# A change to a kernel

A Trainium2 kernel in Tile. Each change is traced through the code before it is run; then its result is given, and at the end why.

## The inputs

From the reference program:

~~~python
D_MODEL = 2048
BATCH = 1
SEQ = 256
DEPTH = 2
N_MIXERS = 2
N_MLA_LAYERS = (DEPTH + 1) // 2
N_SSM_LAYERS = DEPTH // 2
D_FF = 4 * D_MODEL
RMS_EPS = 1e-6
MLA_HEADS = 16
QK_NOPE_DIM = 128
QK_ROPE_DIM = 64
QK_HEAD_DIM = QK_NOPE_DIM + QK_ROPE_DIM
V_HEAD_DIM = 128
Q_LORA_RANK = 512
KV_LORA_RANK = 512
MLA_IN_DIM = Q_LORA_RANK + KV_LORA_RANK + QK_ROPE_DIM
ROPE_THETA = 10000.0
Q_BLOCK = 128
SSM_EXPAND = 2
SSM_D_INNER = SSM_EXPAND * D_MODEL
SSM_HEAD_DIM = 64
SSM_HEADS = SSM_D_INNER // SSM_HEAD_DIM
SSM_GROUPS = 8
SSM_HEADS_PER_GROUP = SSM_HEADS // SSM_GROUPS
SSM_STATE = 128
SSM_CONV_WIDTH = 4
SSM_CHUNK = 256
SSM_CONV_DIM = SSM_D_INNER + 2 * SSM_GROUPS * SSM_STATE
SSM_IN_DIM = SSM_D_INNER + SSM_CONV_DIM + SSM_HEADS
kernel_name = "hybrid_mla_mamba2_sqrelu_trunk"
~~~

The reference program's inputs, by name, type and shape:

~~~text
x: float32 [1, 256, 2048]
positions: int32 [1, 256]
mix_norm_g: float32 [2, 2048]
mlp_norm_g: float32 [2, 2048]
mlp_w_in: float32 [2, 2048, 8192]
mlp_w_out: float32 [2, 8192, 2048]
mla_w_in: float32 [1, 2048, 1088]
mla_q_norm_g: float32 [1, 512]
mla_w_uq: float32 [1, 512, 3072]
mla_kv_norm_g: float32 [1, 512]
mla_w_ukv: float32 [1, 512, 4096]
mla_qk_norm_q: float32 [1, 192]
mla_qk_norm_k: float32 [1, 192]
mla_w_o: float32 [1, 2048, 2048]
ssm_w_in: float32 [1, 2048, 10304]
ssm_conv_w: float32 [1, 4, 6144]
ssm_conv_b: float32 [1, 6144]
ssm_dt_bias: float32 [1, 64]
ssm_a_log: float32 [1, 64]
ssm_d: float32 [1, 64]
ssm_norm_g: float32 [1, 4096]
ssm_w_out: float32 [1, 4096, 2048]
~~~

## The kernel

This version passes the check below. Parts that the changes do not touch are left out, as marked.

~~~python
import math
from contextlib import ExitStack, nullcontext
import numpy as np
import concourse.bacc as bacc
import concourse.bass as bass
import concourse.tile as tile
from concourse import bass_utils, mybir
F32 = mybir.dt.float32
F32R = mybir.dt.float32r
I32 = mybir.dt.int32
AF = mybir.ActivationFunctionType
ALU = mybir.AluOpType
AX = mybir.AxisListType
PSUM = bass.MemoryType.PSUM
P = 128
S = 256
# ... lines 17 to 20 left out
UNITS = 8
# ... lines 22 to 28 left out
def inv_two_pi_parts():
# ... lines 30 to 32 left out
    for _ in range(5):
        e = math.floor(math.log2(float(rest)))
        step = Fraction(2) ** (e - 11)
        part = (rest / step).__floor__() * step
# ... lines 37 to 41 left out
        self.key, self.nk, self.n, self.loads, self.make = key, nk, n, loads, make
class Load:
    def __init__(self, pool, src):
        self.pool, self.src, self.tile = pool, src, None
class Flow:
# ... lines 47 to 63 left out
    def halves(self, raw, n, step=None):
        nc = self.nc
        h = self.pools["wh"].tile([P, 1024], F32R, tag="wh", name=f"wh{self.done}")
        lo = self.pools["wl"].tile([P, 1024], F32R, tag="wl", name=f"wl{self.done}")
# ... lines 68 to 72 left out
    def narrow_halves(self, raw):
        nc = self.nc
        out = []
        for q, p in enumerate(("wh", "wl")):
# ... lines 77 to 79 left out
            nc.scalar.activation(v[:, :, 0], w, AF.Copy)
            nc.vector.tensor_tensor(v[:, :, 1], w, v[:, :, 0].bitcast(F32), ALU.subtract)
            out.append(t)
# ... lines 83 to 88 left out
    def next(self, key):
        j, u = self.at, self.units[self.at]
        assert u.key == key, (u.key, key)
        self.load(j + 1 + self.ahead[0])
        self.convert(j + 1 + self.ahead[1])
        self.at += 1
        return u, self.split.pop(j)
    def more(self, key):
        return self.at < len(self.units) and self.units[self.at].key == key
    def piece(self, key):
        while True:
            u, (h, lo) = self.next(key)
            n = u.nk * u.n
            end = not self.more(key)
            yield (u.nk, h[:, :n].rearrange("p (k n) -> p k n", k=u.nk),
                   lo[:, :n].rearrange("p (k n) -> p k n", k=u.nk), end)
            if end:
                return
def classical(key, src, nk=4, n=512):
    def units(flow):
        out = []
        if n == 64:
            ld = Load("raw", src)
            return [Unit(key, nk, n, [ld], lambda: flow.narrow_halves(ld.tile))]
        for k in range(0, nk, 2):
            ld = Load("raw", src[:, k * n:(k + 2) * n])
            first = key == ("ain", "q", 0)
            out.append(Unit(key, 2, n, [ld], lambda ld=ld, f=first: flow.halves(ld.tile, 2 * n, 512 if f else None)))
        return out
    return units
def part(key, src):
    def units(flow):
        ld = Load("raw", src)
        return [Unit(key, 2, 512, [ld], lambda: flow.halves(ld.tile, 1024))]
    return units
def seven(layer, p, src):
    state = {}
    def quarter(d, i, j):
        return src[2 * i + d // 2, 2 * p + j][:, (d % 2) * 1024:(d % 2) * 1024 + 1024]
    def unit(flow, name, d):
        nc = flow.nc
        st = state.setdefault(d, {})
        add = lambda out, a, b: nc.vector.tensor_tensor(st[out].tile, st[a].tile, st[b].tile, ALU.add)
        halves = lambda q: flow.halves(st[q].tile, 1024)
        def make():
            if name == "N7":
# ... lines 135 to 139 left out
            if name == "N5" and d not in LATE5:
                add("b12", "b11", "b12")
                return halves("b12")
            if name == "N6":
# ... lines 144 to 147 left out
            return halves({"M1": "b11", "N4": "b11", "N5": "b12"}.get(name, name))
# ... lines 149 to 151 left out
        loads = {"M1": lambda: [load("b11", "rx", (0, 0))],
                 "N7": lambda: [load("b12", B12, (0, 1)), load("b22", "raw", (1, 1))],
                 "M2": lambda: [load("M2", "raw", (1, 0))], "N3": lambda: [load("N3", "raw", (1, 1))]}
        return Unit(("s", layer, p, name, d), 2, 512, loads.get(name, list)(), make)
    return unit
class Trunk:
    def __init__(self, tc, ctx, d, out):
        self.tc, self.nc, self.d, self.out = tc, tc.nc, d, out
        nc = self.nc
        pool = lambda name, bufs, **kw: ctx.enter_context(tc.tile_pool(name=name, bufs=bufs, **kw))
# ... lines 162 to 168 stand in the diff
        self.wp = {"raw": pool("raw", 6), "wh": pool("wh", 4), "wl": pool("wl", 4)}
        self.acc = pool("acc", 4, space=PSUM)
        self.sm = pool("sm", 2, space=PSUM)
        self.yp = pool("yp", 2, space=PSUM)
# ... lines 173 to 175 left out
    def name(self, s):
        self.uid += 1
        return f"{s}_{self.uid}"
    def later(self, n, fn):
        self.queue.append([n, fn])
# ... lines 181 to 195 left out
    def scratch(self):
        return self.s2.tile([P, 512], F32, tag="s2", name=self.name("s2"))
    def acc_tile(self):
        return self.acc.tile([P, 512], F32, tag="acc", name=self.name("acc"))
    def bank(self, wide=True):
        if wide == "acc":
            return self.acc_tile()
        self.nsm += 1
        if wide and self.nsm % 2:
            return self.yp.tile([P, 512], F32, tag="yp", name=self.name("yp"))
# ... lines 206 to 211 stand in the diff
        nc.vector.tensor_scalar(v, ssq, 1.0 / width, eps, ALU.mult, ALU.add)
        self.pow = nc.gpsimd.tensor_tensor(r, v, self.mhalf[:, :n], ALU.pow)
        return r
# ... lines 215 to 219 left out
    def square_sum(self, src, acc, scale=1.0):
        n = src.shape[-1]
        junk = self.scratch()
        self.nc.scalar.activation(junk[:, :n], src, AF.Square, scale=scale, accum_out=acc)
    def split_out(self, h, lo, src):
        self.nc.scalar.activation(h, src, AF.Copy)
        self.nc.vector.tensor_tensor(lo, src, h.bitcast(F32), ALU.subtract)
    def transposes(self, src, h, lo, t, wide=True):
        sl = slice(t * P, (t + 1) * P)
        self.transposed(src, h[:, :, sl], lo[:, :, sl], wide)
    def transposed(self, src, h, lo, wide=True):
        b = self.bank(wide)
        for j in range(4):
            self.nc.tensor.transpose(b[:, j * P:(j + 1) * P], src[:, j * P:(j + 1) * P], self.ident)
        self.split_out(h, lo, b.rearrange("p (k n) -> p k n", k=4))
    def block(self, keys, lhs, n=512, accs=None, first=True, last=True, mid=None):
        nc = self.nc
        if accs is None:
            accs = [self.acc_tile() for _ in range(2)]
        kt = 0
        for ik, key in enumerate(keys):
            for nk, wh, wl, end in self.flow.piece(key):
                en = last and ik == len(keys) - 1 and end
                for q in range(nk):
                    for t in range(2):
                        ah, al = lhs(kt + q, t)
                        nc.tensor.matmul(accs[t][:, :n], ah, wh[:, q, :], start=first and kt + q == 0, stop=False)
                        nc.tensor.matmul(accs[t][:, :n], al, wh[:, q, :], start=False, stop=False)
                for q in range(nk):
                    for t in range(2):
                        nc.tensor.matmul(accs[t][:, :n], lhs(kt + q, t)[0], wl[:, q, :], start=False, stop=en and q == nk - 1)
                kt += nk
# ... lines 252 to 255 left out
    def narrow_block(self, key, tiles, then, lag=1):
        nc = self.nc
        w = [t.rearrange("p (k n) -> p k n", n=P) for t in self.flow.next(key)[1]]
# ... lines 259 to 265 stand in the diff
        def fold():
            b = self.bank(False)
            for t in range(2):
                nc.tensor.matmul(b[:, t * 64:(t + 1) * 64], s[:, t * P:(t + 1) * P], self.cst[:, C_SEL:C_SEL + 64],
                                 start=True, stop=True)
            then(b)
        self.later(lag, fold)
# ... lines 273 to 285 stand in the diff
        t = self.gb.tile([P, 512], F32, tag="gb", name=self.name("gb"))
        self.nc.sync.dma_start(t, src)
        return t
# ... lines 289 to 305 stand in the diff
            nc.vector.tensor_tensor(xg, x, g, ALU.mult)
            self.square_sum(x, self.nx_ssq[:, t * 4 + nb:t * 4 + nb + 1])
            self.later(0, lambda h=h, lo=lo, xg=xg: self.transposed(xg, h, lo, wide))
    def boundary_end(self):
        self.xT = self.nx
        self.set_rstd(self.nx_ssq)
    def set_rstd(self, ssq):
        tot = self.stat(2)
        self.nc.vector.tensor_reduce(tot, ssq.rearrange("p (t n) -> p t n", t=2), AX.X, ALU.add)
        r = self.rsqrt(tot, 2, D)
        keep = self.rs_pool[self.phase % 2]
# ... lines 317 to 328 stand in the diff
        cst = self.c.tile([P, C_END], F32, name="cst")
        self.cst = cst
        self.ident = cst[:, C_ID:C_ID + P]
# ... lines 332 to 334 left out
        bank = self.sm.tile([P, 512], F32, tag="sm", name="warmed")
        for _ in range(WARM):
            nc.tensor.matmul(bank, warm[:, :P], warm, start=True, stop=True)
        nc.gpsimd.memset(self.mhalf, -0.5)
        nc.scalar.dma_start(cst[:, C_G0:C_GQ], d["cst"][:, C_G0:C_GQ])
        nc.scalar.activation(self.stat(1), self.mhalf[:, :1], AF.Copy)
        raws = [self.ktile(self.k4, F32) for _ in range(4)]
        parts = [(0, slice(k, k + 1)) for k in range(4)] + [(1, slice(0, 2)), (1, slice(2, 4)), (2, slice(0, 4)), (3, slice(0, 4))]
        def some_x():
            j, k = parts.pop(0)
            nc.sync.dma_start(raws[j][:, k], d["xT"][j][:, k])
        self.flow.load(2, ((0, 512), (512, 1024)), some_x)
        for u in range(3, 7):
            some_x()
# ... lines 349 to 359 stand in the diff
                    nc.vector.tensor_scalar(h[:, k], raws[j][:, k], g, None, ALU.mult)
                else:
                    nc.scalar.activation(h[:, k], raws[j][:, k], AF.Copy, scale=g)
                nc.vector.scalar_tensor_tensor(lo[:, k], raws[j][:, k], g, h[:, k].bitcast(F32), ALU.mult, ALU.subtract)
        split_x(0, (0,))
        self.flow.convert(1)
        split_x(0, (1, 2))
        self.flow.convert(2)
        split_x(0, (3,))
        self.flow.load(7)
# ... lines 370 to 384 left out
    def mlp(self, layer, gain):
        with ExitStack() as ctx:
            mp = ctx.enter_context(self.tc.tile_pool(name="mlp", bufs=1, reuse_waits="tile"))
            for name, n in (("rx", 4), ("ry", 1)):
                self.flow.pools[name] = ctx.enter_context(self.tc.tile_pool(name=name, bufs=n, reuse_waits="tile"))
            self.flow.ahead = (4, 3)
            self.mlp_body(mp, layer, gain)
# ... lines 392 to 408 stand in the diff
        def one():
# ... lines 410 to 424 stand in the diff
        xa, rs = self.xT, self.rs
        us = {}
        def hidden(r, pp, j, t):
            nc.scalar.activation(r, r, AF.Square)
            if (pp, j) not in us:
# ... lines 430 to 445 stand in the diff
        def when(us, fn):
            due.append((at[0] + us, fn))
        def move(us):
            at[0] += us
            for e in [e for e in due if e[0] <= at[0]]:
                due.remove(e)
                e[1]()
        def turn(r, p, j, t, us):
            fn = hidden(r, p, j, t)
            at[1] = max(at[0] + us, at[1] + TR_GAP)
            due.append((at[1], lambda: fn(False)))
        def pair_of_banks(pool):
            return [pool.tile([P, 512], F32, tag=pool.name, name=self.name(pool.name)) for _ in range(2)]
        def products(accs, key, lhs, kt, first, last):
            u, (h, lo) = self.flow.next(key)
            for q in range(2):
                k = 2 * kt + q
                wh, wl = h[:, q * 512:(q + 1) * 512], lo[:, q * 512:(q + 1) * 512]
                for t, b in enumerate(accs):
                    ah, al = lhs(k, t)
                    nc.tensor.matmul(b, ah, wh, start=first and q == 0, stop=False)
                    nc.tensor.matmul(b, ah, wl, start=False, stop=False)
                    nc.tensor.matmul(b, al, wh, start=False, stop=last and q == 1)
        sub = lambda o, a, b: nc.vector.tensor_tensor(o, a, b, ALU.subtract)
        plus = lambda o, a, b: nc.vector.tensor_tensor(o, a, b, ALU.add)
        def relu_in_place(r, t):
            nc.scalar.activation(r, r, AF.Relu, scale=rs[t])
            return r
        def after(name, p):
            if name == "M1":
                v["m1"] = self.scratch()
                nc.scalar.activation(v["m1"], bank["M1"], AF.Copy)
            elif name in ("N5", "N6"):
                v[name] = p
                if v.get("N5") != p or v.get("N6") != p:
                    return
                w, c, e = (self.scratch() for _ in range(3))
                sub(w, bank["N6"], v["m1"])
                plus(c, bank["N5"], w)
                plus(w, bank["N7"], w)
                plus(e, bank["N7"], c)
                v["w"], v["c"] = w, c
                turn(relu_in_place(e, 1), p, 1, 1, TR[0])
            elif name == "N4":
                sub(v["w"], bank["N4"], v["w"])
                turn(relu_in_place(v["w"], 1), p, 0, 1, TR[1])
            elif name == "M2":
                plus(v["m1"], bank["M2"], v["m1"])
                turn(relu_in_place(v["m1"], 0), p, 0, 0, TR[2])
            elif name == "N3":
                plus(v["c"], bank["N3"], v["c"])
                turn(relu_in_place(v["c"], 0), p, 1, 0, TR[3])
        tokens = plan()
        inside = False
        when(5, steps[0])
        when(10, steps[1])
        for tok in tokens:
            key = (tok[0], layer) + tok[1:]
            if tok[0] == "s":
                _, p, name, d = tok
                if not inside:
                    inside = True
                    self.flow.ahead = (6, 3)
                if count.setdefault(name, 0) % 4 == 0:
# ... lines 510 to 530 stand in the diff
            else:
                _, p, nb, o = tok
                if o == 0:
# ... lines 534 to 540 stand in the diff
        if gain is not None:
            self.boundary_begin(gain)
        for nb in range(4):
            keys = [("mo", layer, 7, nb, q) for q in range(2)]
            if gain is None and nb == 3:
# ... lines 546 to 548 left out
            if gain is not None:
# ... lines 550 to 553 left out
        if gain is not None:
            self.boundary_end()
    def result(self, t, nb, cols, acc):
        x = self.x[t][nb][:, cols]
        self.nc.vector.tensor_tensor(x, acc[:, cols], x, ALU.add)
        self.nc.sync.dma_start(self.out[t * P:(t + 1) * P, nb * 512 + cols.start:nb * 512 + cols.stop], x)
    def last_block(self, keys, lhs):
        units = [(wh, wl) for key in keys for nk, wh, wl, end in self.flow.piece(key)]
        for t, cols in ((0, slice(0, 512)), (1, slice(0, 256)), (1, slice(256, 512))):
            acc = self.acc_tile()
            for i, (wh, wl) in enumerate(units):
                for q in range(2):
                    ah, al = lhs(2 * i + q, t)
                    for a, w in ((ah, wh), (al, wh), (ah, wl)):
                        self.nc.tensor.matmul(acc[:, cols], a, w[:, q, cols], start=i + q == 0 and w is wh and a is ah,
                                              stop=i == len(units) - 1 and q == 1 and w is wl)
            self.result(t, 3, cols, acc)
    def rope_tables(self, mp):
        nc = self.nc
        self.cc = mp.tile([P, 4, 64], F32, name="cc")
        self.ss = mp.tile([P, 4, 64], F32, name="ss")
        posf = self.stat(2)
        nc.vector.tensor_copy(posf, self.pos)
        ang = mp.tile([P, 2, 2, 32], F32, name="ang")
        inv = self.cst[:, C_INV:C_INV + 32]
        raw = mp.tile([P, 2, 32], F32, name="angr")
        for t in range(2):
            nc.vector.tensor_scalar(raw[:, t], inv, posf[:, t:t + 1], None, ALU.mult)
        hi = mp.tile([P, 2, 32], F32R, name="angh")
# ... lines 583 to 586 left out
        tot = mp.tile([P, 128], F32, name="angs")
        pr = mp.tile([P, 128], F32, name="angp")
        rd = mp.tile([P, 128], F32, name="angq")
# ... lines 590 to 608 left out
        self.later(3, lambda: self.rope_trig(mp, f, pr))
    def rope_trig(self, mp, f, pr):
# ... lines 611 to 613 left out
        with self.tc.issue_after(self.flow.last.ins):
            nc.scalar.activation(sn, f, AF.Sin, scale=2 * math.pi)
            nc.scalar.activation(cs, f, AF.Sin, scale=math.pi)
# ... lines 617 to 637 left out
    def latent(self, accs, gain, tiles, wide=True):
# ... lines 639 to 647 left out
        for t in range(2):
            cn = self.scratch()
            nc.vector.scalar_tensor_tensor(cn, accs[t], r2[:, t:t + 1], g, ALU.mult, ALU.mult)
            fns.append(lambda t=t, cn=cn: self.transposes(cn, tiles[0], tiles[1], t, wide))
        return fns
    def mla(self, gain):
        nc, d = self.nc, self.d
        with ExitStack() as ctx:
            mp = ctx.enter_context(self.tc.tile_pool(name="mla", bufs=1, reuse_waits="tile"))
            self.mla_body(mp, gain)
    def mla_body(self, mp, gain):
        nc, d = self.nc, self.d
        cq = [mp.tile([P, 4, 256], F32R, name=f"cq{i}") for i in range(2)]
        ckv = [mp.tile([P, 4, 256], F32R, name=f"ckv{i}") for i in range(2)]
        mk = mp.tile([P, 256], F32, name="mk")
        def setup():
            nc.gpsimd.memset(mk[:, 0:P], 0.0)
            nc.gpsimd.tensor_copy(mk[:, P:256], self.cst[:, C_MQ:C_MQ + P])
            self.rope_tables(mp)
        self.later(2, setup)
        xT = self.from_tiles(self.xT)
        accs = self.block([("ain", "q", q) for q in range(4)], xT)
        for fn in self.latent(accs, d["qg"], cq):
            self.later(3, fn)
        kro = mp.tile([P, 2, 64], F32, name="kro")
        krss = mp.tile([P, 4], F32, name="krss")
        kraw = mp.tile([P, 2, 64], F32, name="kraw")
        eps4 = mp.tile([P, 4], F32, name="eps4")
        nc.gpsimd.memset(eps4, EPS)
        def k_rope(b):
            for t in range(2):
                nc.vector.tensor_scalar(kraw[:, t], b[:, t * 64:(t + 1) * 64], self.rs[t], None, ALU.mult)
# ... lines 680 to 683 left out
        self.narrow_block(("ain", "r", 0), self.xT, k_rope, 3)
        accs = self.block([("ain", "c", q) for q in range(4)], xT)
        lat = self.latent(accs, d["kvg"], ckv, False)
        self.rope(mp, kro.unsqueeze(2))
# ... lines 688 to 690 left out
        oT = [(self.ktile(self.k4), self.ktile(self.k4)) for _ in range(4)]
        U = [dict() for _ in range(UNITS)]
        def s0q(u, accs=None, mid=None):
            U[u]["q"] = self.block([("uq", u)], cqT, n=384, accs=accs, mid=mid)
        def q_stats(u):
            accs = U[u]["q"]
# ... lines 697 to 700 left out
            U[u]["qr"] = self.root(ssq, eps4, 4)
        def q_norm(u):
            accs, r = U[u]["q"], U[u]["qr"]
            qn = mp.tile([P, 2, 2 * HD], F32, tag="qn", name=f"qn{u}", bufs=2)
# ... lines 705 to 710 left out
            U[u]["qn"] = qn
        def q_rope(u, ins=None):
            with self.tc.issue_after(ins) if ins else nullcontext():
                self.rope(mp, U[u]["qn"][:, :, 256:384].rearrange("p t (h f) -> p t h f", h=2))
        def s0kv(u, mid=None):
            accs = self.block([("ukv", u)], ckvT, mid=mid)
            v = mp.tile([P, 2, 2, P], F32, tag="v", name=f"v{u}", bufs=3)
# ... lines 718 to 721 left out
            for t in range(2):
                nc.scalar.activation(v[:, t].rearrange("p h f -> p (h f)"), accs[t][:, 256:512], AF.Copy)
            U[u]["kv"], U[u]["kr"], U[u]["v"] = accs, self.root(ssq, krss, 4), v
        def k_norm(u):
            accs, r = U[u]["kv"], U[u]["kr"]
            kn = mp.tile([P, 2, 2 * HD], F32, tag="kn", name=f"kn{u}", bufs=2)
            for t in range(2):
                for h in range(2):
                    rc = r[:, 2 * t + h:2 * t + h + 1]
                    nc.vector.scalar_tensor_tensor(kn[:, t, h * P:(h + 1) * P], accs[t][:, h * P:(h + 1) * P], rc, gk[:, 0:P],
                                                   ALU.mult, ALU.mult)
                    nc.scalar.activation(kn[:, t, 256 + h * 64:320 + h * 64], kro[:, t], AF.Copy, scale=rc)
# ... lines 734 to 740 stand in the diff
            for i in range(2):
                b = self.bank()
                parts = 2 - i
                for j in range(parts):
                    for t in range(2):
                        o = j * 256 + t * P
                        k = (2 * i + j) * P
                        nc.tensor.transpose(b[:, o:o + P], src[:, t, k:k + P], self.ident)
                v = b[:, :parts * 256].rearrange("p (k n) -> p k n", k=parts)
                if i and name == "q":
                    for h in range(2):
                        r = slice(64 * h, 64 * h + 64)
                        nc.scalar.activation(dst[r, 2 + h], b[r, 0:256], AF.Copy)
                elif (i == 0) == (name == "q"):
                    nc.vector.tensor_copy(dst[:, 2 * i:2 * i + parts], v)
                else:
                    nc.scalar.activation(dst[:, 2 * i:2 * i + parts], v, AF.Copy)
# ... lines 758 to 764 stand in the diff
                b = self.bank()
                q0, q1 = qT[:, h], qT[:, 2 + h]
                k0, k1 = kT[:, h], kT[:, 2]
# ... lines 768 to 775 left out
                for i, (a, z) in enumerate(spans):
                    j = 2 * h + i
                    v = p[:, h * 384 + a:h * 384 + z]
                    nc.scalar.activation(v, v, AF.Exp, bias=nm[:, j:j + 1], scale=SCALE, accum_out=sm[:, j:j + 1])
                nc.vector.reciprocal(rc[:, 2 * h:2 * h + 2], sm[:, 2 * h:2 * h + 2])
                for i, (a, z) in enumerate(spans):
                    j = 2 * h + i
                    nc.vector.tensor_scalar(p[:, h * 384 + a:h * 384 + z], p[:, h * 384 + a:h * 384 + z], rc[:, j:j + 1],
                                            None, ALU.mult)
# ... lines 785 to 791 stand in the diff
                    nc.tensor.transpose(b[:, i * P:(i + 1) * P], p[:, h * 384 + i * P:h * 384 + (i + 1) * P], self.ident)
                if h == 0:
                    nc.vector.tensor_copy(pT[:, 0:384], b[:, 0:384])
                else:
                    nc.scalar.activation(pT[:, 384:768], b[:, 0:384], AF.Copy)
            U[u]["pT"] = pT
        def s4(u):
            pT, v = U[u]["pT"], U[u]["v"]
            b = self.bank()
            for h in range(2):
                o = h * 256
                nc.tensor.matmul(b[:, o:o + 256], v[:, 0, h], pT[:, h * 384:h * 384 + 256], start=True, stop=False)
                nc.tensor.matmul(b[:, o + P:o + 256], v[:, 1, h], pT[:, h * 384 + 256:h * 384 + 384], start=False, stop=True)
            h, lo = oT[u // 2]
            k = (u % 2) * 2
            self.split_out(h[:, k:k + 2], lo[:, k:k + 2], b.rearrange("p (k n) -> p k n", k=2))
            U[u].clear()
        lhs = self.from_tiles(oT)
        wo = lambda nb, qs: [("wo", q, nb) for q in qs]
        def wob(nb, q, accs=None):
            return self.block(wo(nb, [q]), self.from_tiles(oT, 4 * q), accs=accs, first=q == 0, last=q == 3)
        s0q(0)
        s0q(1, [self.yp.tile([P, 512], F32, tag="yp", name=self.name("yp")) for _ in range(2)],
            lambda: [fn() for fn in lat])
# ... lines 816 to 820 left out
        for u in range(UNITS):
# ... lines 822 to 826 left out
            if u >= 1:
                s1(u - 1, "k")
# ... lines 829 to 836 left out
                s2(u - 1)
            if u >= 2:
                s4(u - 2)
# ... lines 840 to 846 stand in the diff
        wob(0, 1, a0)
        s4(UNITS - 2)
        s2(UNITS - 1)
# ... lines 850 to 858 left out
        for nb in (2, 3):
            self.finalize(nb, self.block(wo(nb, range(4)), lhs))
        self.boundary_end()
    def ssm(self, gain):
        with ExitStack() as ctx:
            sp = ctx.enter_context(self.tc.tile_pool(name="ssm", bufs=1, reuse_waits="tile"))
            dp = ctx.enter_context(self.tc.tile_pool(name="cum", bufs=1, space=bass.MemoryType.DRAM))
            self.ssm_body(sp, dp, gain)
    def ssm_body(self, sp, dp, gain):
        nc, d, cst = self.nc, self.d, self.cst
        xT = self.from_tiles(self.xT)
        rs, rsh = self.rs, self.rsh
        rs2 = self.rs_pool[(self.phase - 1) % 2][:, 0:2]
# ... lines 872 to 876 left out
        cumD = dp.tile([64, S], F32, name="cumD")
# ... lines 878 to 889 left out
        xD = dp.tile([S + 3, GROUPS * 512], F32, name="xD")
        def zeros():
            z = self.scratch()[:96, :P]
# ... lines 893 to 895 left out
        def behind(what):
            return self.tc.issue_after(getattr(self.flow, what).ins)
        def conv(ev, ct, dst, lag):
            def half(j):
                b = self.bank(early[0])
# ... lines 901 to 904 left out
                a = self.scratch()
                for k in range(2):
# ... lines 907 to 909 left out
                    nc.scalar.activation(o, s, AF.Identity, bias=cst[:, C_CB + c:C_CB + c + 1], scale=wc(3))
# ... lines 911 to 913 left out
                th = self.scratch()
                nc.scalar.activation(th, a, AF.Tanh, scale=0.5)
                nc.vector.scalar_tensor_tensor(dst(j), th, 1.0, a, ALU.add, ALU.mult)
            self.later(lag, lambda: half(0))
            self.later(lag + 1, lambda: half(1))
        def evac(accs):
            ev = []
            for t in range(2):
                e = self.scratch()
                nc.scalar.activation(e, accs[t], AF.Copy, scale=rs[t])
                ev.append(e)
            return ev
        def bc_block(name, i):
            accs = self.block([("si", name, i, q) for q in range(4)], xT)
            t = self.ktile(self.k4, F32)
# ... lines 929 to 987 left out
        def x_block(g):
            cw = []
            def weights():
                cw.append(sp.tile([P, 2560], F32, tag="cw", name=f"cw{g}", bufs=1))
# ... lines 992 to 994 left out
            xt = sp.tile([P, 2, 512], F32, tag="xtm", name=f"xtm{g}", bufs=3)
# ... lines 996 to 1020 left out
            def ahead():
# ... lines 1022 to 1027 left out
                xw = self.scratch()
# ... lines 1029 to 1042 left out
        def pump():
            for _ in range(2 if len(hq) > HEAD_BACKLOG else 1):
                if hq:
                    g, i, dg = hq.pop(0)
# ... lines 1047 to 1049 left out
        def head(g, i, dg):
            h = 8 * g + i
            cm = sp.tile([P, S], F32, tag="cm", name=f"cm{h}", bufs=4)
            nc.sync.dma_start(cm, cumD[h:h + 1].to_broadcast([P, S]))
            m = sp.tile([P, 256], F32, tag="mt", name=f"mt{h}", bufs=9)
            half = lambda t: m[:, t * P:(t + 1) * P]
            for t in range(2):
                nc.scalar.activation(half(t), cm[:, t * P:(t + 1) * P], AF.Relu, bias=pcum[:, t, h:h + 1], scale=-1.0)
            nc.scalar.activation(m, m, AF.Exp, scale=-1.0)
            for t in range(2):
                nc.vector.scalar_tensor_tensor(half(t), half(t), dt[:, t, h:h + 1], cb[g][:, 256 * t:256 * t + P],
                                               ALU.mult, ALU.mult)
            batch.append((i, half))
# ... lines 1063 to 1066 left out
            def products():
                y = [self.yp.tile([P, 512], F32, tag="yp", name=f"y{g}_{t}") for t in range(2)]
                for j, part in heads:
                    o = slice(j * 64, (j + 1) * 64)
                    for t in range(2):
                        for c in (slice(0, 64), slice(64, 128)):
                            nc.tensor.matmul(y[t][c, o], part(t)[:, c], xg[g][t][:, o], start=True, stop=True)
                for t in range(2):
                    x = xg[g][t]
                    nc.gpsimd.tensor_tensor(x, x, dg, ALU.mult)
                    if t:
                        nc.gpsimd.tensor_tensor(x, x, far[g], ALU.add)
                    nc.vector.scalar_tensor_tensor(x, x, 0.5, y[t], ALU.mult, ALU.add)
                ready.add(g)
            self.later(1, products)
        yT = [None] * GROUPS
        def z_block(g):
            accs = self.block([("si", "z", g, q) for q in range(4)], xT)
# ... lines 1085 to 1087 left out
            for t in range(2):
                w = self.scratch()
                nc.scalar.activation(w, accs[t], AF.Tanh, scale=rsh[t])
                nc.vector.scalar_tensor_tensor(w, w, 1.0, accs[t], ALU.add, ALU.mult)
                ws.append(w)
            yT[g] = (self.ktile(self.k4), self.ktile(self.k4))
            def gate():
# ... lines 1095 to 1097 left out
                for t in range(2):
                    x = xg[g][t]
                    nc.gpsimd.tensor_tensor(x, ws[t], x, ALU.mult)
                    self.square_sum(x, ssq[:, t:t + 1], scale=rs[t])
# ... lines 1102 to 1112 left out
        for step in SSM_ORDER:
            kind, i = step[0], int(step[1])
            if step == "C1":
                early[0] = False
            if kind in "BC":
                bc_block(kind, i)
# ... lines 1119 to 1122 left out
            elif kind == "d":
                dt_block()
            elif kind == "x":
                x_block(i)
            elif kind == "z":
                z_block(i)
            elif i < 3:
# ... lines 1130 to 1136 stand in the diff
                        accs[nb] = self.block([("so", 6, nb)], self.from_tiles(yT[6:8]), last=False)
                    for nb in pair:
                        self.block([("so", 7, nb)], self.from_tiles(yT[7:8]), accs=accs[nb], first=False)
                        self.finalize(nb, accs[nb], False)
# ... lines 1141 to 1144 left out
             "x7", "z5", "z6", "o2a", "z7", "o2b", "o3"]
B12 = "raw"
WARM = 9
LATE5 = ()
TR = (10, 8, 7, 7, 5)
TR_GAP = 4
PAUSE = 2.7
def merged(p, blocks):
    main = [(n, d) for d in range(4) for n in ("M1", "N7", "N5", "N6") if n != "N5" or d not in LATE5]
    late = [(n, d) for d in range(4) for n in ("N5", "N4") if n == "N4" or d in LATE5]
    second = [(n, d) for d in range(4) for n in ("M2",)] + [("N3", d) for d in range(4)]
    units = [(b, o) for b, n in blocks for o in range(n)]
    vector = {"M1": 1.22, "N4": 1.22, "M2": 1.22, "N3": 1.22}
    pe = 28 * 1.36 + 2.72 * len(units) + 16 * 0.11
# ... lines 1159 to 1161 left out
    def ready(n, d):
        if n in ("N4", "N5"):
            return t >= done.get(("N6", d), 1e9) + 12 or (n, d) in main
        if n == "M2":
            return t >= done.get(("M1", 3), 1e9) + 7
        if n == "N3":
            return t >= max(done.get((q, 3), 1e9) for q in ("N5", "N6")) + 7
        return True
    while main or late or second or units:
        op = next((q for q in (late, main, second) if q and ready(*q[0])), None)
        filler = t >= rest and len(units) > (4 if p == 7 and op else 0)
        if filler and (op is None or work > t * ve / pe - 2):
            b, o = units.pop(0)
            out.append(b + (o,))
# ... lines 1176 to 1178 left out
        else:
            if op is None:
                op = late or second
            n, d = op.pop(0)
            out.append(("s", p, n, d))
            t, work = t + 1.36, work + (1.22 if n == "N5" and d in LATE5 else vector.get(n, 2.44))
            done[n, d] = t
            if n in ("N5", "N6") and d == 3 and {("N5", 3), ("N6", 3)} <= set(done):
                work += 2.73
            elif d == 3 and n in ("N4", "M2", "N3"):
# ... lines 1189 to 1196 left out
def sequence(d):
    seq = []
    add = lambda *a: seq.append(classical(*a))
# ... lines 1200 to 1219 left out
    def mlp(i):
        mi, mo = d[f"mi{i}"], d[f"mo{i}"]
        unit = [seven(i, p, mi) for p in range(8)]
        for tok in plan():
            if tok[0] == "s":
# ... lines 1225 to 1231 stand in the diff
                add(("mo", i, 7, nb, q), mo[14 + q, nb])
    mlp(0)
    col = lambda name, i: {"z": 0, "x": 8, "B": 16, "C": 18}[name] + i
    si = lambda name, i: [add(("si", name, i, q), d["si"][q, col(name, i)]) for q in range(4)]
    so = lambda k, nb: add(("so", k, nb), d["so"][k, nb])
    for step in SSM_ORDER:
        kind, i = step[0], int(step[1])
        if kind in "xzBC":
            si(kind, i)
        elif kind == "d":
            add(("si", "dt", 0, 0), d["sidt"], 16, 64)
        elif i < 3:
            for nb in range(4) if len(step) == 2 else ((0, 1) if step[2] == "a" else (2, 3)):
                so(2 * i, nb), so(2 * i + 1, nb)
        else:
            for pair in ((0, 1), (2, 3)):
                for k in (6, 7):
                    for nb in pair:
                        so(k, nb)
    mlp(1)
    return seq
# ... lines 1253 to 1259 left out
        k.ssm(d["g"][2])
        k.mlp(1, None)
        k.drain()
# ... lines 1263 to 1268 stand in the diff
    return np.ascontiguousarray(np.broadcast_to(v.reshape(-1, 1, n), (v.size // n, P, n)))
def kernel(x, positions, mix_norm_g, mlp_norm_g, mlp_w_in, mlp_w_out,
           mla_w_in, mla_q_norm_g, mla_w_uq, mla_kv_norm_g, mla_w_ukv,
# ... lines 1272 to 1274 left out
    f = lambda a: np.asarray(a)
    x = f(x).reshape(S, D)
    a = {}
    a["x"] = np.ascontiguousarray(x)
    a["xT"] = np.ascontiguousarray(x.T.reshape(4, 4, P, S).transpose(0, 2, 1, 3))
    a["pos"] = np.ascontiguousarray(f(positions).reshape(2, P).T)
    mi, wi = f(mla_w_in)[0], f(ssm_w_in)[0]
    a["ain"] = pieces(mi[:, :1024])
    a["ainr"] = narrow(mi[:, 1024:])
    a["uq"] = pieces(f(mla_w_uq)[0], 384)[0]
    kv = f(mla_w_ukv)[0].reshape(512, UNITS, 2, 2, P).transpose(0, 1, 3, 2, 4).reshape(512, 4096)
    a["ukv"] = pieces(kv)[0]
# ... lines 1287 to 1292 stand in the diff
    a["so"] = pieces(f(ssm_w_out)[0])
    a["g"] = np.stack([rows(f(mlp_norm_g)[0], 512), rows(f(mix_norm_g)[1], 512), rows(f(mlp_norm_g)[1], 512)])
    a["qg"] = rows(f(mla_q_norm_g)[0], 512)[0]
    a["kvg"] = rows(f(mla_kv_norm_g)[0], 512)[0]
    a["sng"] = rows(f(ssm_norm_g)[0], 512)
    a["dsk"] = rows(np.repeat(f(ssm_d)[0], 64), 512)
    one = np.ones((P, P), np.float32)
    upper = np.triu(one, 1)
    sel = np.concatenate([np.eye(64, dtype=np.float32)] * 2, 0)
    inv = (10000.0 ** (-np.arange(0, 64, 2, dtype=np.float64) / 64)).astype(np.float32)
    rep = lambda v: np.broadcast_to(f(v).reshape(1, -1), (P, f(v).size))
    taps = np.concatenate([f(ssm_conv_w)[0], f(ssm_conv_b)], 0)[:, :4096]
    a["cwx"] = rows(taps.reshape(5, 8, 512).transpose(1, 0, 2), 2560)
    cw = f(ssm_conv_w)[0].reshape(4, 48, P).transpose(2, 1, 0).reshape(P, 192)
    a["cst"] = np.ascontiguousarray(np.concatenate([
        np.eye(P, dtype=np.float32), f(mix_norm_g)[0].reshape(16, P).T, rep(f(mla_qk_norm_q)[0]), rep(f(mla_qk_norm_k)[0]),
        upper * np.float32(NEG), np.triu(one), sel, rep(inv), rep(f(ssm_dt_bias)[0]),
        rep(f(ssm_a_log)[0]), cw, f(ssm_conv_b)[0].reshape(48, P).T], axis=1, dtype=np.float32))
    assert a["cst"].shape[1] == C_END
    nc = bacc.Bacc("TRN2", target_bir_lowering=False, num_devices=1, dynamic_dma_scratch_size=2048)
    d = {k: nc.dram_tensor(k, v.shape, I32 if k == "pos" else F32, kind="ExternalInput").ap() for k, v in a.items()}
    out = nc.dram_tensor("out", (S, D), F32, kind="ExternalOutput").ap()
# ... lines 1315 to 1317 left out
    return res.results[0]["out"].reshape(1, S, D)
~~~

## The check

Each version is built for the chip and then run in the instruction-level simulator with its race detector on. The run must end, and the outputs must be finite and agree with the reference within bounds. A version can fail by a data race, a semaphore race, a deadlock, NaN or inf, wrong values, a read of memory that it has not written, or a refusal by the build. The simulator fills memory that was never written with NaN and refuses most reads of bytes that still belong to an earlier tile. Tile gives a tile its slot at its first write; tiles of one tag take their slots in the order in which the code first writes them, while other ready work may be reordered; a deadlock over slots is found when the kernel is built.

## Change 1, to the kernel above

~~~diff
--- before.py
+++ after.py
@@ -162,7 +162,7 @@
         self.c = pool("const", 1)
         self.st = pool("stat", 24)
         self.res = pool("res", 1)
-        self.xtp = pool("xt", 8)
+        self.xtp = pool("xt", 4)
         self.k4 = pool("k4", 8)
         self.s2 = pool("s2", 7)
         self.gb = pool("gb", 2)
@@ -206,6 +206,8 @@
         return self.sm.tile([P, 512], F32, tag="sm", name=self.name("sm"))
     def ktile(self, pool, dt=F32R):
         return pool.tile([P, 4, 256], dt, tag=pool.name, name=self.name(pool.name))
+    def pair(self, dt=F32R):
+        return self.xtp.tile([P, 2, 4, 256], dt, tag="xt", name=self.name("xt"))
     def rsqrt(self, ssq, n, width, eps=EPS, scale=None):
         nc = self.nc
         v, r = self.stat(n), self.stat(n)
@@ -259,7 +261,7 @@
         acc = self.bank(False)
         for kt in range(16):
             for i in range(2):
-                nc.tensor.matmul(acc[:, :256], w[kt // 8][:, kt % 8], tiles[kt // 4][i][:, kt % 4],
+                nc.tensor.matmul(acc[:, :256], w[kt // 8][:, kt % 8], tiles[kt // 4][:, i, kt % 4],
                                  start=kt == 0 and i == 0, stop=kt == 15 and i == 1)
         s = self.scratch()
         nc.vector.tensor_copy(s[:, :256], acc[:, :256])
@@ -273,13 +275,13 @@
         self.tick()
     def from_tiles(self, tiles, off=0):
         def lhs(kt, t):
-            h, lo = tiles[(kt + off) // 4]
+            w = tiles[(kt + off) // 4]
+            h, lo = w if isinstance(w, (tuple, list)) else (w[:, 0], w[:, 1])
             sl = slice(t * P, (t + 1) * P)
             return h[:, (kt + off) % 4, sl], lo[:, (kt + off) % 4, sl]
         return lhs
-    def boundary_begin(self, gain, by_tile=False):
-        self.nx = {} if by_tile else [None] * 4
-        self.by_tile = by_tile
+    def boundary_begin(self, gain):
+        self.nx = [None] * 4
         self.nx_ssq = self.stat(8)
         self.nx_gain = gain
     def gain_tile(self, src):
@@ -289,17 +291,9 @@
     def finalize(self, nb, accs, wide=True):
         nc = self.nc
         g = self.gain_tile(self.nx_gain[nb])
-        if not self.by_tile:
-            self.nx[nb] = (self.ktile(self.xtp), self.ktile(self.xtp))
-        elif nb % 2 == 0:
-            for t in range(2):
-                self.nx[nb // 2, t] = [self.ktile(self.xtp).rearrange("p a b -> p (a b)").rearrange("p (k n) -> p k n", n=P)
-                                       for _ in range(2)]
+        self.nx[nb] = self.pair()
         for t in range(2):
-            if self.by_tile:
-                h, lo = (v[:, 4 * (nb % 2):4 * (nb % 2) + 4] for v in self.nx[nb // 2, t])
-            else:
-                h, lo = (v[:, :, t * P:(t + 1) * P] for v in self.nx[nb])
+            h, lo = (self.nx[nb][:, i, :, t * P:(t + 1) * P] for i in range(2))
             x = self.x[t][nb]
             nc.vector.tensor_tensor(x, accs[t], x, ALU.add)
             xg = self.scratch()
@@ -317,12 +311,26 @@
         self.phase += 1
         self.nc.gpsimd.tensor_copy(keep[:, 0:2], r)
         self.nc.gpsimd.tensor_scalar(keep[:, 2:4], r, 0.5, None, ALU.mult)
+        self.nc.gpsimd.tensor_tensor(keep[:, 4:6], r, r, ALU.mult)
         self.rs = [keep[:, t:t + 1] for t in range(2)]
+        self.rssq = [keep[:, 4 + t:5 + t] for t in range(2)]
         self.rsh = [keep[:, 2 + t:3 + t] for t in range(2)]
-    def add_residual(self, nb, accs):
+    def add_residual(self, nb, accs, scale=None):
         for t in range(2):
             x = self.x[t][nb]
-            self.nc.vector.tensor_tensor(x, accs[t], x, ALU.add)
+            if scale:
+                self.nc.vector.scalar_tensor_tensor(x, accs[t], scale[t], x, ALU.mult, ALU.add)
+            else:
+                self.nc.vector.tensor_tensor(x, accs[t], x, ALU.add)
+    def column_unit(self, acc, unit, xw, half):
+        h, lo = (v.rearrange("p (k n) -> p k n", n=P) for v in unit)
+        nc = self.nc
+        high = lambda k: nc.tensor.matmul(acc.rearrange("p (i n) -> p i n", i=2), h[:, k], xw[2 * half + k // 4][:, :, k % 4],
+                                          start=half == 0 and k == 0, stop=half == 1 and k == 7)
+        low = lambda k: nc.tensor.matmul(acc[:, 0:256], lo[:, k], xw[2 * half + k // 4][:, 0, k % 4], start=False, stop=False)
+        for k in range(8):
+            for fn in ((low, high) if half and k == 7 else (high, low)):
+                fn(k)
     def start(self, seq):
         nc, d = self.nc, self.d
         self.flow = Flow(nc, self.wp, seq, (6, 3))
@@ -349,11 +357,11 @@
             self.flow.load(u)
         self.pos = self.c.tile([P, 2], I32, name="pos")
         self.x = [[self.res.tile([P, 512], F32, name=f"x{t}{n}") for n in range(4)] for t in range(2)]
-        self.rs_pool = [self.c.tile([P, 4], F32, name=f"rs{i}") for i in range(2)]
+        self.rs_pool = [self.c.tile([P, 6], F32, name=f"rs{i}") for i in range(2)]
         self.phase = 0
-        self.xT = [(self.ktile(self.xtp), self.ktile(self.xtp)) for _ in range(4)]
+        self.xT = [self.pair() for _ in range(4)]
         def split_x(j, ks):
-            h, lo = self.xT[j]
+            h, lo = self.xT[j][:, 0], self.xT[j][:, 1]
             for k in ks:
                 g = cst[:, C_G0 + 4 * j + k:C_G0 + 4 * j + k + 1]
                 if (j, k) == (0, 0):
@@ -392,17 +400,22 @@
     def combinations(self, mp, xa):
         nc = self.nc
         f, S = {}, {}
+        def part(i, t, c, q):
+            return xa[2 * i + c][:, q, :, t * P:(t + 1) * P]
         def whole(i, t):
             pool = "rx" if len(f) < 3 else "ry"
             f[i, t] = self.flow.pools[pool].tile([P, 1024], F32, tag=pool, name=self.name("xf"))
-            h, lo = (v.rearrange("p k n -> p (k n)").bitcast(F32) for v in xa[i, t])
-            nc.vector.tensor_tensor(f[i, t], h, lo, ALU.add)
+            for c in range(2):
+                o = f[i, t][:, c * 512:(c + 1) * 512].rearrange("p (k n) -> p k n", n=P)
+                nc.vector.tensor_tensor(o, part(i, t, c, 0).bitcast(F32), part(i, t, c, 1).bitcast(F32), ALU.add)
             return f[i, t]
-        def put(name, src, pool):
-            S[name] = [(self.ktile(self.xtp).rearrange("p a b -> p (a b)") if pool is None else
-                        pool.tile([P, 1024], F32R, name=self.name("s" + name))).rearrange("p (k n) -> p k n", n=P)
-                       for _ in range(2)]
-            self.split_out(*[v.rearrange("p k n -> p (k n)") for v in S[name]], src)
+        def put(name, src):
+            v = [mp.tile([P, 1024], F32R, name=self.name("s" + name)) for _ in range(2)]
+            self.split_out(*v, src)
+            S[name] = lambda k: [w[:, k * P:(k + 1) * P] for w in v]
+        def operand(i, t):
+            return lambda k: [part(i, t, k // 4, q)[:, k % 4] for q in range(2)]
+        S["M1"], S["N4"], S["M2"] = operand(0, 0), operand(1, 1), operand(1, 0)
         def less(out, a, b):
             nc.vector.tensor_tensor(out, a, b, ALU.subtract)
             return out
@@ -410,15 +423,18 @@
             a21, a11 = whole(0, 1), whole(0, 0)
             a22 = whole(1, 1)
             less(a22, a21, a22)
-            put("N5", a22, mp)
+            put("N5", a22)
             f["s1"] = a22
         def two():
-            put("N7", less(f[0, 1], f[0, 1], f[0, 0]), mp)
-            put("N6", less(f[0, 0], f[0, 0], f["s1"]), mp)
+            put("N7", less(f[0, 1], f[0, 1], f[0, 0]))
+            put("N6", less(f[0, 0], f[0, 0], f["s1"]))
             a12 = whole(1, 0)
             less(a12, a12, f[0, 0])
         def three():
-            put("N3", f[1, 0], None)
+            for c in range(2):
+                src = f[1, 0][:, c * 512:(c + 1) * 512].rearrange("p (k n) -> p k n", n=P)
+                self.split_out(part(0, 1, c, 0), part(0, 1, c, 1), src)
+            S["N3"] = operand(0, 1)
         return S, (one, two, three)
     def mlp_body(self, mp, layer, gain):
         nc = self.nc
@@ -430,16 +446,19 @@
                 us[pp, j] = (self.ktile(self.k4), self.ktile(self.k4))
             h, lo = us[pp, j]
             return lambda wide: self.transposes(r, h, lo, t, wide)
-        def relu(src, t):
-            r = self.scratch()
-            nc.scalar.activation(r, src, AF.Relu, scale=rs[t])
-            return r
-        def lhs_x(kt, t):
-            return [v[:, kt % 8] for v in xa[kt // 8, t]]
+        def column(p, j, f, acc):
+            if f == 0:
+                us[p, j] = (self.ktile(self.k4), self.ktile(self.k4))
+            h, lo = us[p, j]
+            r = self.scratch()[:, 0:256]
+            nc.scalar.activation(r, acc[:, 256:512], AF.Copy)
+            nc.vector.tensor_tensor(r, acc[:, 0:256], r, ALU.add)
+            nc.scalar.activation(r, r, AF.Relu)
+            nc.scalar.activation(r, r, AF.Square)
+            self.split_out(h[:, f], lo[:, f], r)
         def lhs_u(pp):
             return self.from_tiles([us[pp, 0], us[pp, 1]])
         S, steps = self.combinations(mp, xa)
-        S["M1"], S["N4"], S["M2"] = xa[0, 0], xa[1, 1], xa[1, 0]
         out, bank, v, count = {}, {}, {}, {}
         due = []
         at = [0.0, 0.0]
@@ -510,21 +529,21 @@
                     pool = self.sm if name == "N7" else self.acc
                     bank[name] = pool.tile([P, 512], F32, tag=pool.name, name=self.name("st"))
                 count[name] += 1
-                products([bank[name]], key, lambda k, t: [x[:, k] for x in S[name]], d,
+                products([bank[name]], key, lambda k, t: S[name](k), d,
                          count[name] % 4 == 1, count[name] % 4 == 0)
                 if count[name] % 4 == 0:
                     after(name, p)
                 move(1.36)
             elif tok[0] == "c":
                 _, p, j, o = tok
-                if o == 0:
-                    out["c"] = pair_of_banks(self.yp if j else self.acc)
-                products(out["c"], key, lhs_x, o, o == 0, o == 7)
-                if o == 7:
-                    for t in range(2):
-                        turn(relu(out["c"][t], t), p, j, t, TR[4])
-                    if j:
-                        when(3, steps[2])
+                if o % 2 == 0:
+                    pool = self.yp if j else self.acc
+                    out["c"] = pool.tile([P, 512], F32, tag=pool.name, name=self.name("cf"))
+                self.column_unit(out["c"], self.flow.next(key)[1], xa, o % 2)
+                if o % 2:
+                    column(p, j, o // 2, out["c"])
+                if o == 7 and j:
+                    when(3, steps[2])
                 if o % 2:
                     self.tick()
                 move(2.72)
@@ -534,7 +553,7 @@
                     out[nb] = pair_of_banks(self.yp)
                 products(out[nb], key, lhs_u(p), o, o == 0, o == 3)
                 if o == 3:
-                    self.add_residual(nb, out.pop(nb))
+                    self.add_residual(nb, out.pop(nb), None if p else self.rssq)
                 move(2.72)
         move(1e9)
         assert not self.queue
@@ -734,7 +753,9 @@
             U[u]["kn"] = kn
         def s1(u, name):
             src = U[u][name + "n"]
-            dst = self.ktile(self.xtp, F32)
+            if name == "q":
+                U[u]["qk"] = self.pair(F32)
+            dst = U[u]["qk"][:, 0 if name == "q" else 1]
             if name == "q":
                 nc.gpsimd.memset(dst[64:128, 2], 0.0)
                 nc.gpsimd.memset(dst[0:64, 3], 0.0)
@@ -758,7 +779,8 @@
             U[u][name + "T"] = dst
         def s2(u):
             qT, kT = U[u]["qT"], U[u]["kT"]
-            p = self.ktile(self.xtp, F32).rearrange("p a b -> p (a b)")
+            U[u]["pp"] = self.pair(F32)
+            p = U[u]["pp"][:, 0].rearrange("p a b -> p (a b)")
             mx, nm, sm, rc = self.stat(4), self.stat(4), self.stat(4), self.stat(4)
             spans = ((0, P), (P, 384))
             for h in range(2):
@@ -785,7 +807,7 @@
             U[u]["p"] = p
         def s3(u):
             p = U[u]["p"]
-            pT = self.ktile(self.xtp, F32).rearrange("p a b -> p (a b)")
+            pT = U[u]["pp"][:, 1].rearrange("p a b -> p (a b)")
             for h in range(2):
                 b = self.bank()
                 for i in range(3):
@@ -840,7 +862,7 @@
             s1(u, "q")
             if u < UNITS - 1:
                 k_norm(u)
-        self.boundary_begin(gain, True)
+        self.boundary_begin(gain)
         a1 = wob(1, 0)
         s1(UNITS - 1, "k")
         s3(UNITS - 2)
@@ -1130,7 +1152,7 @@
                 for nb in range(4) if len(step) == 2 else ((0, 1) if step[2] == "a" else (2, 3)):
                     self.add_residual(nb, o_block(i, nb))
             else:
-                self.boundary_begin(gain, True)
+                self.boundary_begin(gain)
                 for pair in ((0, 1), (2, 3)):
                     accs = {}
                     for nb in pair:
@@ -1225,7 +1247,10 @@
                 seq.append(lambda flow, t=tok: [unit[t[1]](flow, *t[2:])])
             else:
                 kind, p, j, o = tok
-                src = mi[o // 2, 2 * p + j] if kind == "c" else mo[2 * p + o // 2, j]
+                if kind == "c":
+                    seq.append(part((kind, i) + tok[1:], d[f"mc{i}"][j, o // 2, o % 2]))
+                    continue
+                src = mo[2 * p + o // 2, j]
                 seq.append(part((kind, i) + tok[1:], src[:, (o % 2) * 1024:(o % 2) * 1024 + 1024]))
         for nb in range(4):
             for q in range(2):
@@ -1263,6 +1288,9 @@
 def pieces(w, n=512):
     K, N = w.shape
     return np.ascontiguousarray(w.reshape(K // 512, 4, P, N // n, n).transpose(0, 3, 2, 1, 4)).reshape(K // 512, N // n, P, 4 * n)
+def columns(w):
+    K, N = w.shape
+    return np.ascontiguousarray(w.reshape(2, 8, P, N // P, P).transpose(3, 0, 2, 1, 4)).reshape(N // P, 2, P, 1024)
 def narrow(w):
     return np.ascontiguousarray(w.reshape(16, P, 64).transpose(1, 0, 2)).reshape(P, 1024)
 def rows(v, n):
@@ -1287,6 +1315,7 @@
     a["wo"] = pieces(f(mla_w_o)[0])
     for i in range(2):
         a[f"mi{i}"] = pieces(f(mlp_w_in)[i])
+        a[f"mc{i}"] = columns(f(mlp_w_in)[i][:, :1024]).reshape(2, 4, 2, P, 1024)
         a[f"mo{i}"] = pieces(f(mlp_w_out)[i])
     a["si"] = pieces(wi[:, :10240])
     a["sidt"] = narrow(wi[:, 10240:])
~~~

### Trace

1. The diff in order, without judgement.
- Pool `xt` goes from 8 bufs to 4. New `pair()` makes `[P, 2, 4, 256]` under tag `xt`.
- `narrow_block` and `from_tiles` index the pair. `boundary_begin` loses `by_tile`. `finalize` allocates one pair per `nb`.
- `set_rstd` adds `keep[:, 4:6]` (r squared) and `rssq`; `rs_pool` widens to 6. `add_residual` takes a scale.
- `column_unit` is new: transposed products into one PSUM bank.
- `start` builds `xT` from pairs.
- `combinations` reads through `part`, and step three writes N3 in place into `xa[0]`, `xa[1]`.
- `mlp_body`: `column` replaces relu and turn for "c" tokens, one bank per two units, and the residual of p = 0 is scaled.
- MLA `s1`, `s2`, `s3` share pairs `qk` and `pp`; both `boundary_begin` calls lose `True`.
- `sequence` and `kernel` feed "c" units from new `mc0`, `mc1`, made by `columns`.

2. Does the pool change the space? Before: 8 x 4096 B = 32768 B per partition. After: 4 x 8192 B = 32768 B. No growth there. `rs_pool` adds 16 B of payload, and N3 no longer takes `xt` slots.

3. Can the MLA pairs starve? The order of first writes is qk0, pp0, qk1, pp1, and so on. In a middle trip u = 4: `s1(3,"k")` writes half 1 of qk3, `s2(3)` opens pp3, `s4(2)` ends pp2, `s1(4,"q")` opens qk4. At most qk3, pp3, pp2, qk4 are in use, which is 4 slots, and qk3's last readers are in `s2(3)`, traced earlier. At the end `s2(7)` opens pp7 after `s4(6)`, so the slots of qk6 and pp6 are free for two boundary pairs. Pairs 2 and 3 follow blocks that read `oT[3]`, which needs `s4(7)`. The names also hold: `U[u]["qk"]` is set by the "q" call in trip u, before the "k" call of trip u+1. No cycle shows in the printed lines.

4. Are the new operands legal? `high` writes `acc` as `[P, 2, 256]`, 512 fp32, exactly 2 KiB: one bank, as the Trainium skill's PSUM page allows per matmul. Its moving operand `xw[...][:, :, k % 4]` is 2 x 256 elements with dim 0 as the partition. `keep[:, 4:6]` is a GpSimd product of SBUF tiles, so no PSUM is touched. In `column`, the vector add has one PSUM input, `acc[:, 0:256]`.

5. Are the accumulation flags right? Half 0, k = 0 runs `high` first with start set over all 512 columns, and `low` then adds onto columns 0 to 255. A middle trip, half 0, k = 4, adds only. Half 1, k = 7 runs `low` and then `high` with stop. The skill's PSUM page says `first_mm` clears the whole bank; no other group opens in this bank meanwhile. The group closes correctly.

6. Is the arithmetic the same? `columns` puts row half*1024 + k*128 + p at unit [block, half], partition p, piece k. `xw[2*half + k//4]` at `k % 4` is the same row. Block j*4 + f lands in `us[p, j]` piece f, which matches `mo[2*p + o//2]`. relu(rs*a) squared equals rs squared times relu(a) squared, and the p = 0 residual applies `rssq`. In-place N3 overwrites token half 1 of `xa[0]`, `xa[1]` only after the last column unit is traced and after `whole(0, 1)`; M1, N4 and M2 use other quarters. The values agree, provided "c" tokens exist only for p = 0; `plan` is partly left out.

7. Who writes `xa` before its first read? `finalize` does not write the pair at once: `self.later(0, lambda h=h, lo=lo, xg=xg: self.transposed(xg, h, lo, wide))`. `later` only does `self.queue.append([n, fn])`, so the transposes are issued at a following `tick`. For nb = 3 in MLA the last lines are `self.finalize(nb, self.block(...))` and `self.boundary_end()`. The block, with any tick inside it, is evaluated before `finalize` queues the two transposes of pair 3. `boundary_end` and `set_rstd` hold no tick.

8. Does a tick come before the first MLP reads? `mlp` opens pools, sets `ahead` and calls `mlp_body`; up to the token loop that defines functions, calls `combinations`, `plan` and two `when`. None ticks. `flow.next` loads and converts weights, and `move` runs only `due`. Inside "c" the tick stands after the unit: `if o % 2: self.tick()`. Lines 1253 to 1259, which call `mla` and the first `mlp`, are left out; the printed `k.ssm(d["g"][2])` is followed directly by `k.mlp(1, None)`, though the tail of `ssm_body` is left out too.

9. Must the "c" units come first? `N7` needs `S["N7"]` from step two, queued for 10 us, and `N5` needs step one at 5 us. Each "c" unit advances 2.72, and two give 5.44, so step one, which reads all four pairs, runs just after the tick of o = 1. The schedule thus relies on that tick to flush the queue, and "c" tokens lead.

10. Which pairs do the first units read? In the old code unit o read k tiles 2o and 2o+1: o = 0 and o = 1 stayed within nb 0, and nb 3 was first read at o = 6, after three ticks. New o = 0, half 0: `xw[0]`, `xw[1]`. New o = 1, half 1: k = 0 to 3 reads `xw[2]`, k = 4 to 7 reads `xw[3]`. This `column_unit` is traced before the tick of o = 1, so the matmuls on `xw[3]` precede in program order the only writes of that pair.

11. Can Tile's dependencies repair that? Tile orders accesses as traced: a read followed by a write gives write-after-read, so the transposes are placed behind the matmuls. The pair gets its slot at its first write, so at the read it has no bytes of its own; the slot it would use last held another tile (a q/k or probability pair). The lo operands of pair 3 are read too, since `high` streams both halves.

12. Weighing. Space, MLA slots, PSUM flags and layout hold. The early read is fixed by program order rather than by timing, and comes in the first column of the first MLP. It would also spoil values, but the unwritten read is met first. A build-time stop or hang over the missing slot is a lesser possibility, and a tick in the unseen caller lines would be needed to escape. The forecast is a read of memory not yet written for that tile.

Verdict before the run: it reads memory that it has not written, or goes out of bounds (chance of passing: 8 in 100).

### Result

The version read memory that it had not written, or went out of bounds.

~~~text
RuntimeError: Attempt to read data for sbuf tensor xt_380_3008 (id: 567) accessed memory that's potentially conflicting with
  - xt_341_2405 (line 210, 
~~~

## Trying a fix

Step 10 found this read. Line 210 is the allocation in `pair`, and belongs to the earlier tile `xt_341_2405`; the cut message gives no line for `xt_380_3008`, likely boundary pair 3. A `tick` before `plan` must issue its queued transposes, for both calls of `mlp_body`.

~~~diff
--- before.py
+++ after.py
@@ -515,4 +515,5 @@
                 plus(v["c"], bank["N3"], v["c"])
                 turn(relu_in_place(v["c"], 0), p, 1, 0, TR[3])
+        self.tick()
         tokens = plan()
         inside = False
~~~

The transposes queued with lag 0 now precede the first `column_unit`, so all four pairs are written before they are read. The old kernel needed only one tick before step one, so one should flush both token halves. No tile is added. Banks are opened in another order, but each is evacuated at once. The unseen body of `tick` and a fault hidden in the new column path or the shared pairs remain risks. Chance of passing: 80 in 100.

The patched version passed the check.

The run confirms that a `tick` traced before the first `column_unit` clears the unwritten read; the patched version was not run on a chip. The patch cures the fault at both calls of `mlp_body` and keeps all of change 1. It also traces those transposes ahead of unit o = 0, which does not read pair 3; unit o = 1 is the first that needs them. The end of `boundary_end` would be another place. That one tick flushes both token halves was inferred without the body of `tick`.

## Why change 1 failed

The write of the bytes that a read uses must be traced before that read, since Tile orders accesses as traced. The rule comes from the check's stated refusal and the code's order. Before the change, the tick of o = 1 came ahead of every read of what `finalize` queued for nb = 3, if the "c" tokens lead. On a chip the matmuls would multiply an earlier tile's bytes, because the later writes are ordered behind the read (not run).

The trace in hindsight. The forecast was right, by the right cause. Steps 7 and 10 decided it. One clause of step 10 is false: in the passing kernel nb 3 was not first read at o = 6. The old units read k tiles 2o and 2o+1, so among the units it came first at o = 6, after the ticks of o = 1, 3 and 5. Step one's `whole(1, 1)`, however, reads it already in the `move` after o = 1 (5.44 against 5, if the "c" tokens lead, as step 9 holds), after the tick of o = 1 alone.

Steps 8 and 9 rested on left-out lines: the callers of the first MLP, the body of `tick` and the order in `plan`. Step 11's guess at the slot's earlier holder is only partly settled: the message names another `xt` pair without its role. The failing run, with the pass after one added tick, bears out that no unseen tick flushed the pair in time. Step 3's absence of a slot deadlock is borne out by the build, and the patched version's pass bears out the space, flags and arithmetic of steps 2 and 4 to 6.

To carry over. Where producers are queued and flushed by a tick, a change to the order in which a consumer walks its operands needs a count of the ticks traced before the first read of each operand, above all the one queued last.
